# A change to a kernel

A Trainium2 kernel in raw Bass. Each change is traced through the code before it is run; then its result is given, and at the end why.

## The inputs

From the reference program:

~~~python
D_MODEL = 1024
BATCH = 1
SEQ = 512
DEPTH = 2
GRID_W = 64
CTX_LEN = 256
HEAD_DIM = 64
A_HEADS = D_MODEL // 128
A_KV_HEADS = A_HEADS // 4
A_GROUP = A_HEADS // A_KV_HEADS
B_HEADS = D_MODEL // 256
B_VDIM = 2 * HEAD_DIM
A_WIDTH = A_HEADS * HEAD_DIM
B_WIDTH = B_HEADS * B_VDIM
D_MIX = A_WIDTH + B_WIDTH
A_Q = A_HEADS * HEAD_DIM
A_KV = A_KV_HEADS * HEAD_DIM
B_QK = B_HEADS * 2 * HEAD_DIM
B_V = B_HEADS * B_VDIM
COL_SIZES = (A_Q, A_KV, A_KV, B_QK, B_QK, B_V)
D_IN = sum(COL_SIZES)
D_FF = ((8 * D_MODEL // 3 + 127) // 128) * 128
CONV_W = 3
Q_BLOCK = 128
ROPE_THETA = 10000.0
EPS = 1e-6
kernel_name = "hybrid_gqa_diffattn_convffn_dit"
_drawn_inputs = setup_inputs
def setup_inputs(seed: int = 0) -> dict:
    key = jax.random.key(seed)
    ks = jax.random.split(key, 24)
    f32 = jnp.float32
    nrm = lambda k, shape, s: jax.random.normal(k, shape, f32) * s
    return {
        "x": nrm(ks[0], (BATCH, SEQ, D_MODEL), 1.0),
        "c": nrm(ks[1], (BATCH, D_MODEL), 1.0),
        "ctx": nrm(ks[2], (BATCH, CTX_LEN, D_MODEL), 1.0),
        "c_ctx": nrm(ks[3], (D_MODEL,), 1.0),
        "w_ada": nrm(ks[4], (DEPTH, D_MODEL, 6 * D_MODEL), 0.3 * D_MODEL ** -0.5),
        "b_ada": nrm(ks[5], (DEPTH, 6 * D_MODEL), 0.02),
        "g_attn": 1.0 + nrm(ks[6], (DEPTH, D_MODEL), 0.02),
        "w_in": nrm(ks[7], (DEPTH, D_MODEL, D_IN), D_MODEL ** -0.5),
        "g_qa": 1.0 + nrm(ks[8], (DEPTH, HEAD_DIM), 0.02),
        "g_ka": 1.0 + nrm(ks[9], (DEPTH, HEAD_DIM), 0.02),
        "lam_q1": nrm(ks[10], (DEPTH, HEAD_DIM), 0.1),
        "lam_k1": nrm(ks[11], (DEPTH, HEAD_DIM), 0.1),
        "lam_q2": nrm(ks[12], (DEPTH, HEAD_DIM), 0.1),
        "lam_k2": nrm(ks[13], (DEPTH, HEAD_DIM), 0.1),
        "g_sub": 1.0 + nrm(ks[14], (DEPTH, B_VDIM), 0.02),
        "w_o": nrm(ks[15], (DEPTH, D_MIX, D_MODEL), D_MIX ** -0.5),
        "g_ffn": 1.0 + nrm(ks[16], (DEPTH, D_MODEL), 0.02),
        "w_up": nrm(ks[17], (DEPTH, D_MODEL, 2 * D_FF), D_MODEL ** -0.5),
        "conv_w": nrm(ks[18], (DEPTH, CONV_W, 2 * D_FF), CONV_W ** -0.5),
        "conv_b": nrm(ks[19], (DEPTH, 2 * D_FF), 0.02),
        "w_down": nrm(ks[20], (DEPTH, D_FF, D_MODEL), D_FF ** -0.5),
        "g_final": 1.0 + nrm(ks[21], (D_MODEL,), 0.02),
    }
def setup_inputs(seed=0):
    import zlib
    import numpy as np
    out = dict(_drawn_inputs(seed))
    spreads = {}
    factors = {'g_attn': 8.0,
     'g_qa': 8.0,
     'g_ka': 8.0,
     'lam_q1': 8.0,
     'lam_k1': 8.0,
     'lam_q2': 4.483,
     'lam_k2': 3.747,
     'g_sub': 8.0,
     'g_ffn': 8.0,
     'conv_b': 8.0,
     'g_final': 2.742}
    for name, (base, spread) in spreads.items():
        noise = np.random.default_rng([zlib.crc32(name.encode()), seed]).standard_normal(out[name].shape)
        drawn = base * np.exp(spread * noise) if base else spread * noise
        out[name] = __import__('jax').numpy.asarray(drawn.astype(out[name].dtype))
    for name, factor in factors.items():
        out[name] = (out[name] * factor).astype(out[name].dtype)
    return out
~~~

## The kernel

This version passes the check below. Parts that the changes do not touch are left out, as marked.

~~~python
import math
from contextlib import ExitStack
import concourse.bass as bass
from concourse import mybir
D = 1024
DEPTH = 2
SEQ, CTX = 512, 256
TOK = SEQ + CTX
GRID_W = 64
P = 128
HD = 64
KT = D // P
A_HEADS, A_KV, B_HEADS = D // 128, D // 512, D // 256
FF_TILES = ((8 * D // 3 + 127) // 128)
EPS = 1e-6
SCALE = HD ** -0.5
N_ADA = 6 * KT
UNIT = 1024
PARTS = [8, 8, FF_TILES - 16]
IN_TILES = 3 * A_HEADS // 4 + 3 * B_HEADS
FIRST_TILES = 2
B_TILE = 6
HEAD_ROWS = 2 * (B_TILE - 1)
LAYER_UNITS = IN_TILES + KT + 2 * FF_TILES + len(PARTS) * KT
N_UNITS = DEPTH * LAYER_UNITS
RAW, RING = 2, 4
PROBS = 8
TURNS = 2
K_STEP = {0: 2, 1: 4}
FIRST_ADA = 2 * KT
FIRST_GROUP = 4
# ... lines 32 to 37 stand in the diff
S_GATTN = S_BADA + DEPTH * N_ADA
S_GFFN = S_GATTN + DEPTH * KT
S_GFIN = S_GFFN + DEPTH * KT
S_CONV = S_GFIN + KT
S_GSUB = S_CONV + DEPTH * 2 * FF_TILES * 4
S_GQ = S_GSUB + DEPTH
S_GK = S_GQ + DEPTH
S_SEL = S_GK + DEPTH
S_C = S_SEL + 5 * HEAD_ROWS
S_END = S_C + 2 * KT
LAM_COLS = DEPTH * 4 * HD
def token_groups(l):
    return [(0, SEQ), (SEQ, TOK)] if l < DEPTH - 1 else [(0, SEQ)]
def unit0(l):
    return l * LAYER_UNITS
def in_unit(l, u):
    return unit0(l) + u
def wo_unit(l):
    return unit0(l) + IN_TILES
def up_unit(l, part):
    return wo_unit(l) + KT + sum(2 * n + KT for n in PARTS[:part])
def down_unit(l, part):
    return up_unit(l, part) + 2 * PARTS[part]
def bank_of(c):
    return 2 * ((c % LAYER_UNITS - IN_TILES) % 4)
def unit_runs(a, b):
    runs = []
    while a < b:
        n = (b - a) // RING
        runs.append((a, RING, n) if n else (a, b - a, 1))
        a += runs[-1][1] * runs[-1][2]
    return runs
def evac_index(n):
    l, r = divmod(n, LAYER_UNITS)
    return l * (LAYER_UNITS - IN_TILES) + r - IN_TILES
# ... lines 73 to 80 left out
def mixing_plan(l, counts):
# ... lines 82 to 89 left out
    for g, j, half in a_order:
        t0 = groups[g][0] + half * 256
        items.append(dict(kind="A", g=g, j=j, t0=t0, t1=t0 + 256, lanes=4))
# ... lines 93 to 116 left out
    for y in units:
        u = y["u"]
        if u < B_TILE:
            at = [-20 + u] * 3
        else:
            w = windows[(u - B_TILE) // 3]
            at = spread(*w, 4)[(u - B_TILE) % 3:][:1] * 3
            step = (w[1] - w[0]) / 3
            at = [w[0] + step * ((u - B_TILE) % 3 + f) for f in (0, .5, 1)]
        y["at"] = at
        y["P"], y["EV"] = [], []
        y["width"] = y["groups"][-1][1]
    def project(y):
        u = y["u"]
        y["slices"] = []
        for g, (t0, t1) in enumerate(y["groups"]):
# ... lines 133 to 136 left out
            else:
                n = K_STEP[g]
                ks = [range(k, k + n) for k in range(0, KT, n)]
                pos = spread(y["at"][g], y["at"][g + 1], len(ks))
                for k, at in zip(ks, pos):
# ... lines 142 to 145 left out
                    p = op("PE", "P", (t1 - t0) / 2250 * 3 * n + .01, at, need, y=y, g=g, bank=at_bank, ks=k,
# ... lines 147 to 150 left out
            ev = op("ACT", "EV", .62 if g == 0 else .4, y["at"][g + 1] - .3, [p] + (raw or []), y=y, g=g, bank=at_bank,
# ... lines 152 to 154 left out
            if u < B_TILE and y["what"] != "v":
# ... lines 156 to 158 left out
                sq = op("ACT", "SQ", .62 if g == 0 else .4, y["at"][g + 1] - .25, [p] + older, y=y, g=g, bank=at_bank,
# ... lines 160 to 162 left out
    def rope(y):
        u = y["u"]
        before = rope_free.get(u < 12)
        y["temps"] = None
        if u >= 12 and not before:
            y["temps"] = [it for it in items if it["kind"] == "A"][-1]["S"][-1]
        pos = y["at"][1]
# ... lines 170 to 174 left out
    def split(y, need, wide):
        u = y["u"]
        pos = y["at"][2]
        y["HI"] = op("ACT", "HI", .85 if wide else .62, pos, need, y=y)
        y["LO"] = op("DVE", "LO", 1. if wide else .7, pos + .05, [y["HI"]], y=y)
    def weights(c):
# ... lines 181 to 183 left out
        x["WH"] = op("ACT", "WH", 1.06, y["at"][-1] - .5, [y["P"][-1]], c=c, P=y["P"][-1])
        x["WL"] = op("POOL", "WL", 2.45, y["at"][-1] - .5, [x["WH"]], c=c, WH=x["WH"])
# ... lines 186 to 188 left out
    for u in range(B_TILE):
# ... lines 190 to 192 left out
        if y["what"] != "v":
            rope(y)
            y["place"] = len(normed)
            y["ST"] = op("PE", "ST", 1.3 * y["width"] / TOK, y["at"][1] + 1.2,
# ... lines 197 to 219 left out
    def turn_values(y, banks, us0):
        y["VT"], y["VH"], y["VL"] = [], [], []
        for n, (k0, k1) in enumerate([(0, 4), (4, 6)]):
            before = dict(bank.get(banks[n], {}))
            vt = op("PE", "VT", .11 * (k1 - k0), y["at"][2] + .02 * n, y["EV"] + list(before.values()), y=y, n=n, k0=k0, k1=k1,
                    bank=banks[n], before=before)
            vh = op("ACT", "VH", .62 if n == 0 else .4, y["at"][2], [vt], y=y, n=n, VT=vt, k0=k0, k1=k1, bank=banks[n])
            vl = op("DVE", "VL", .68 if n == 0 else .42, y["at"][2], [vh], y=y, n=n, VH=vh, k0=k0, k1=k1, bank=banks[n])
# ... lines 228 to 257 left out
    def home(y):
# ... lines 259 to 261 left out
        elif b == 1:
            last = [it for it in items if it["kind"] == "A" and it["j"] == 2][-1]
# ... lines 264 to 268 left out
    def attention(it):
# ... lines 270 to 285 left out
        for qi, qt in enumerate(it["qt"]):
            at = n - 1 + (qi + .2) / nq
# ... lines 288 to 293 left out
            s = op("PE", "S", 1.15 if wide else .45, at, need, it=it, qt=qt, qi=qi, pair=n_pair, before=prev_pair, front=front)
            s["EX"], s["MX"], s["RC"] = [], [], []
            for m in range(2):
                sid = 2 * n_pair + m
                r = sid % 8
                mx = op("DVE", "MX", .95 if wide else .42, at - .5, [s] + rs_user.get(r, []), sid=sid, S=s, m=m, it=it)
# ... lines 300 to 309 left out
                ex = op("ACT", "EX", 1.12 if wide else .58, at - .5, need, sid=sid, S=s, m=m, it=it, lane=lane,
                        MX=mx, tmp=n_pair % 2, tmp_before=ptmp_user.get(n_pair % 2, [None])[0] if B and m else None)
                rcp = op("DVE", "RC", .17, at - .45, [ex] + ri_user.get(r, []), sid=sid, EX=ex,
# ... lines 313 to 316 left out
                if not B:
                    ps = op("POOL", "PS", 1.42 if wide else .65, at - .4, [rcp], it=it, lane=lane, r=r, RC=rcp, CB=None)
# ... lines 319 to 321 left out
                elif m == 1:
                    cb = op("DVE", "CB", 1.45 if wide else .75, at - .4, [rcp, s["RC"][0]], S=s, it=it, sid=sid, lane=lane,
                            RC=rcp, tmp=n_pair % 2)
                    ptmp_user[n_pair % 2] = [cb]
                    ps = op("POOL", "PS", 1.42 if wide else .65, at - .35, [cb], it=it, lane=lane, r=(sid - 1) % 8,
# ... lines 327 to 339 left out
        for j, kt in enumerate(it["kt"]):
# ... lines 341 to 355 left out
            if j == 0:
                need += [prev_item["done"]] if prev_item else plan["FM"]
# ... lines 358 to 368 left out
        it["done"] = it["OC"]
        if not B:
            it["OA"] = op("DVE", "OA", .68, n + .9, [it["OC"]], it=it)
            it["done"] = it["OA"]
# ... lines 373 to 426 left out
def backbone(nc, x_in, cc_in, small_in, lam_in, tab_in, sel_in, first_in, ada_in, w_in, out, x_spill):
# ... lines 428 to 434 left out
    KB = 1024
    R_X = base
    R_H = R_X + 32 * KB
    R_QKV = R_H + 48 * KB
    R_O = R_QKV + 54 * KB
    R_W = R_O + 24 * KB
    R_TAB = R_W + 40 * KB
    R_SMALL = R_TAB + 4 * KB
    at = [R_SMALL]
    def place(name, shape, dt, offset):
        return nc.alloc_sbuf_tensor_at(name, shape, dt, offset=offset)
    def small(name, shape, dt=f32):
# ... lines 447 to 449 left out
        a = place(name, shape, dt, at[0])
        at[0] += -(-n // 32) * 32
# ... lines 452 to 462 left out
    a_sq = [place(f"a_sq{i}", [P, TOK], f32, R_X + (12 + 3 * i) * KB) for i in range(2)]
    sel_rows = place("sel_rows", [HEAD_ROWS, 5, P], f32, R_X + 18 * KB)
    head_r = place("head_r", [HEAD_ROWS, TOK], f32, R_X + 20 * KB + 512)
    b_home = [36, 12, 36, 12]
    kb_hi = [place(f"kb_hi{b}", [P, TOK], f32r, R_QKV + (b_home[b] + 0) * KB) for b in range(B_HEADS)]
    kb_lo = [place(f"kb_lo{b}", [P, TOK], f32r, R_QKV + (b_home[b] + 3) * KB) for b in range(B_HEADS)]
    qb_hi = [place(f"qb_hi{b}", [P, TOK], f32r, R_QKV + (b_home[b] + 6) * KB) for b in range(B_HEADS)]
    qb_lo = [place(f"qb_lo{b}", [P, TOK], f32r, R_QKV + (b_home[b] + 9) * KB) for b in range(B_HEADS)]
    vb_hi = [place(f"vb_hi{b}", [P, TOK // P, P], f32r, R_QKV + (b_home[b] + 12) * KB) for b in range(B_HEADS)]
    vb_lo = [place(f"vb_lo{b}", [P, TOK // P, P], f32r, R_QKV + (b_home[b] + 15) * KB) for b in range(B_HEADS)]
    ptmp = [place(f"ptmp{i}", [P, TOK], f32, R_QKV + (30 + 3 * i) * KB) for i in range(2)]
    b_raw = [place(f"b_raw{i}", [P, TOK], f32, R_O + (18 + 3 * i) * KB) for i in range(2)]
    rope_at = [R_O + 12 * KB, R_QKV]
    straight = [place(f"straight{i}", [P, SEQ], f32, rope_at[i]) for i in range(2)]
    swapped = [place(f"swapped{i}", [P, SEQ], f32, rope_at[i] + 2 * KB) for i in range(2)]
    c_bc = place("c_bc", [P, 2, D], f32, R_X + 24 * KB)
    sqsum = place("sqsum", [P, TOK], f32, R_QKV + 48 * KB)
    h_hi = place("h_hi", [P, KT, TOK], f32r, R_H)
    h_lo = place("h_lo", [P, KT, TOK], f32r, R_H + 24 * KB)
    y_sb = place("y_sb", [P, KT, SEQ], f32, R_H)
    osq = place("osq", [P, 2, TOK], f32, R_QKV + 48 * KB)
    oh = place("oh", [P, KT, TOK], f32r, R_QKV)
    ol = place("ol", [P, KT, TOK], f32r, R_QKV + 24 * KB)
    a_hi = place("a_hi", [P, 8, TOK], f32r, R_QKV)
    a_lo = place("a_lo", [P, 8, TOK], f32r, R_QKV + 24 * KB)
    o_sb = place("o_sb", [P, KT, TOK], f32, R_O)
    conv_g = place("conv_g", [P, TOK], f32, R_O)
    conv_v = place("conv_v", [P, TOK], f32, R_O + 3 * KB)
    sqt = place("sqt", [P, 2, TOK], f32, R_O)
    ht = place("ht", [P, 2, TOK], f32, R_O + 6 * KB)
    ada_first = place("ada_first", [P, FIRST_ADA, D], f32, R_H)
    mod_row = place("mod_row", [2, FIRST_ADA * P], f32, R_QKV + 20 * KB)
    ada_b = [place(f"ada_b{i}", [P, D], f32, R_O + (14 + 4 * i) * KB) for i in range(2)]
    ada_junk = place("ada_junk", [P, D], bf16, R_O + 12 * KB)
    ada_lead = [place(f"ada_lead{i}", [P, D], f32, R_QKV + (28 + 4 * i) * KB) for i in range(2)]
    junk_lead = place("junk_lead", [P, D], bf16, R_O + 16 * KB)
    ada_mid = place("ada_mid", [P, MID_SLOTS, D], f32, R_H)
    lamv = place("lamv", [P, DEPTH, 4, HD], f32, R_O)
    w_raw = place("w_raw", [P, RAW, UNIT], f32, R_W)
    w_hi = place("w_hi", [P, RING, UNIT], f32r, R_W + 8 * KB)
    w_lo = place("w_lo", [P, RING, UNIT], f32r, R_W + 24 * KB)
    tabs = place("tabs", [P, 2, SEQ], f32, R_TAB)
    sm = small("sm", [P, S_END])
    mod = small("mod", [P, 2, DEPTH * N_ADA])
    ada_sum = small("ada_sum", [P, 2, 4])
    gs1 = small("gs1", [P, 2, KT])
    gs2 = small("gs2", [P, 2, KT])
    silu_cols = small("silu_cols", [P, KT, 2])
    eps = small("eps", [P, 1])
    zero = small("zero", [P, 1])
    act_scrap = small("act_scrap", [P, 1])
    lamw = small("lamw", [P, 4])
    nlam = small("nlam", [P, DEPTH])
    gsub = small("gsub", [P, DEPTH])
    gq_scaled = small("gq_scaled", [P, DEPTH])
    nb = small("nb", [P, 8])
    rs = small("rs", [P, 8])
    ri = small("ri", [P, 8])
# ... lines 521 to 526 stand in the diff
            return ada_lead[c % 2], c_bc, junk_lead
        return ada_b[c % 2], c_bc, ada_junk
    def raw_of(y):
        return a_raw[y["u"]] if y["u"] < B_TILE else b_raw[y["u"] % 2]
    def halves_of(y):
        u = y["u"]
        if u == 0:
            return ka_hi, ka_lo
        if u < B_TILE:
            return qa_hi[u - FIRST_TILES], qa_lo[u - FIRST_TILES]
        b = (u - B_TILE) // 3
        return (kb_hi[b], kb_lo[b]) if y["what"] == "k" else (qb_hi[b], qb_lo[b])
    ident = sm[:, S_IDENT:S_IDENT + P]
    ones = sm[:, S_ONES:S_ONES + P]
    ctx = ExitStack()
    with ctx:
        ps = ctx.enter_context(nc.psum_tensor("ps", [P, 8, 512], f32))
        def sem(name):
            return ctx.enter_context(nc.semaphore(name))
        small_loaded = sem("small_loaded")
        x_loaded = sem("x_loaded")
        c_loaded = sem("c_loaded")
        c_ready = sem("c_ready")
        silu_cols_done = sem("silu_cols_done")
        mod_row_done = sem("mod_row_done")
        mod_row_copied = sem("mod_row_copied")
        first_mod_done = sem("first_mod_done")
        ada_loaded = [sem("ada_loaded0"), sem("ada_loaded1")]
        first_ada_loaded = [sem(f"first_ada_loaded{i}") for i in range(FIRST_ADA // FIRST_GROUP)]
        ada_used = sem("ada_used")
        w_loaded = [sem("w_loaded0"), sem("w_loaded1")]
        w_hi_done = sem("w_hi_done")
        w_lo_done = sem("w_lo_done")
        unit_done = sem("unit_done")
        proj_done = sem("proj_done")
        proj_copied = sem("proj_copied")
        squared = sem("squared")
        swapped_done = sem("swapped_done")
# ... lines 565 to 579 left out
        mid_loaded = [sem(f"mid_loaded{i}") for i in range((MID_END - MID_ADA) // ADA_GROUP)]
# ... lines 581 to 618 left out
        class Steps:
            def __init__(self, eng, s):
                self.eng, self.s, self.n, self.i, self.per, self.k = eng, s, 0, 0, 0, 0
            def mark(self, ins):
                self.k += 1
                ins.then_inc(self.s, 1)
            def wait(self):
                self.eng.wait_ge(self.s, self.i * self.per + (self.n + self.k))
            def __call__(self, ins):
                self.mark(ins)
# ... lines 629 to 645 left out
        def wait_output(e, it):
            if it["kind"] == "A":
# ... lines 648 to 674 left out
        def _(sp):
# ... lines 676 to 679 left out
            def load_ada(c, i=0, first=False):
                if not first:
                    sp.wait_ge(ada_used, 4 * i + (c - 1))
                sp.dma_start(ada_place(c, i)[0][:, :], ada_in[4 * i + c, :, :]).then_inc(ada_loaded[c % 2], 16)
            def load_c(dst=c_bc):
                sp.dma_start(dst[:, :, :].rearrange("p a k -> p (a k)"),
                             cc_in.partition_broadcast(P)).then_inc(c_loaded, 16)
# ... lines 687 to 724 left out
            def load_mid(g):
                first = g * ADA_GROUP
                b = slice(first % MID_SLOTS, first % MID_SLOTS + ADA_GROUP)
                a = slice(MID_ADA + first, MID_ADA + first + ADA_GROUP)
                if first >= MID_SLOTS:
                    sp.wait_ge(ada_used, MID_ADA + first + ADA_GROUP - MID_SLOTS)
                sp.dma_start(ada_mid[:, b, :], ada_in[a, :, :].rearrange("a p k -> p a k")).then_inc(mid_loaded[g], 16)
            sp.wait_ge(proj_done, plans[0]["units"][-1]["P"][-1]["no"])
            n_mid = (MID_END - MID_ADA) // ADA_GROUP
            for g in range(MID_SLOTS // ADA_GROUP):
# ... lines 735 to 737 left out
            for d in range(RAW, KT):
                load_unit(wo_unit(0) + RING + d)
                if d < RAW + n_mid - MID_SLOTS // ADA_GROUP:
                    load_mid(MID_SLOTS // ADA_GROUP + d - RAW)
# ... lines 742 to 766 left out
        def _(pool):
# ... lines 768 to 780 left out
            def mixing(plan):
                for x in plan["order"]["POOL"]:
                    if x["kind"] == "WL":
                        split_unit(x["c"])
                    elif x["kind"] == "R1":
# ... lines 786 to 790 left out
                        elif y["temps"]:
                            for done in scores_done:
                                pool.wait_ge(done, y["temps"]["no"])
                        nc.gpsimd.tensor_tensor(straight[home][:, :], raw_of(y)[:, 0:SEQ], tabs[:, 0, :], ALU.mult) \
                            .then_inc(straight_done, 1)
                    elif x["kind"] == "R2":
# ... lines 797 to 799 left out
                        nc.gpsimd.tensor_tensor(swapped[home][:, :], swapped[home][:, :], tabs[:, 1, :], ALU.mult) \
                            .then_inc(swapped_scaled, 1)
                    else:
# ... lines 803 to 809 left out
                        nc.gpsimd.tensor_tensor(buf, buf, ri[:, r:r + 1].broadcast_to([P, k]),
                                                ALU.mult).then_inc(scaled_done, 1)
# ... lines 812 to 818 left out
        def _(pe):
# ... lines 820 to 851 left out
            def mixing(plan):
# ... lines 853 to 939 left out
                def values(x):
# ... lines 941 to 950 left out
                    if it["kind"] == "A":
# ... lines 952 to 1093 left out
        def _(act):
            A = nc.scalar.activation
            step = Steps(act, act_step)
            def unit_hi(c, i=0):
# ... lines 1098 to 1100 left out
                A(w_hi[:, c % RING, :], w_raw[:, c % RAW, :], ACT.Copy).then_inc(w_hi_done, 1)
            def stats_sd(s, cols, width, n):
# ... lines 1103 to 1108 left out
                A(n_sd[:, 0:cols], ps[:, 5, 0:cols], ACT.Sqrt, bias=eps[:, :], scale=1.0 / width).then_inc(sd_done, 1)
            def norm_hi(j):
# ... lines 1111 to 1114 left out
                stats_sd(("norm", j), n_tiles(groups), D, j)
                if j == len(norms) - 1:
                    return
                if j == 0:
                    for n in range(RAW, RING):
                        unit_hi(n)
                    for g in range(FIRST_ADA // FIRST_GROUP):
                        act.wait_ge(mod_row_done, g + 1)
                        width = FIRST_GROUP * P
                        A(mod_row[:, g * width:(g + 1) * width], ps[0:2, g, 0:width], ACT.Copy) \
                            .then_inc(mod_row_copied, 1)
                for k in range(KT):
                    for g, (t0, t1) in enumerate(groups):
                        n = hs + k * len(groups) + g
                        act.wait_ge(ht_done, n + 1)
                        A(h_hi[:, k, t0:t1], ht[:, k % 2, t0:t1], ACT.Identity,
                          bias=mod[:, g, l * N_ADA + sh + k:l * N_ADA + sh + k + 1]).then_inc(h_hi_done, 1)
            def sqrt_table():
                A(act_scrap[:, :], sm[:, 0:1], ACT.Sqrt)
            def square_x(d, j, groups, i=0):
                T = groups[-1][1]
                n = KT * j + d
                if not (isinstance(i, int) and n < 2):
                    act.wait_ge(sqsum_done, 4 * i + (n - 1))
                A(sqt[:, d % 2, 0:T], x_sb[:, 4 * i + d, 0:T], ACT.Square).then_inc(sq_done, 1)
            def mixing(plan):
                l, units = plan["l"], plan["units"]
                def evacuate(x):
# ... lines 1143 to 1151 left out
                    if y["what"] == "v" or (y["what"] == "k" and y["u"] >= B_TILE):
                        ins = A(dst, src, ACT.Copy)
                    elif y["u"] >= B_TILE:
                        ins = A(dst, src, ACT.Copy, scale=SCALE)
                    else:
                        gain = gq_scaled[:, l:l + 1] if y["what"] == "q" else sm[:, S_GK + l:S_GK + l + 1]
                        ins = A(dst, src, ACT.Identity, bias=zero[:, :], scale=gain)
                    ins.then_inc(proj_copied, 1)
                def square(x):
# ... lines 1161 to 1165 left out
                    A(a_sq[x["place"] % 2][:, t0:t1], ps[:, x["bank"], 0:t1 - t0], ACT.Square).then_inc(squared, 1)
                def high(x):
                    y = x["y"]
                    n = y["width"]
                    if y["u"] < B_TILE:
                        act.wait_ge(head_normed, y["FM"]["no"])
                        if y["u"] >= 4 and l == 0:
                            act.wait_ge(ada_used, 3 * KT)
# ... lines 1174 to 1177 left out
                    A(halves_of(y)[0][:, 0:n], raw_of(y)[:, 0:n], ACT.Copy).then_inc(qk_hi_done, 1)
# ... lines 1179 to 1188 left out
                def values_hi(x):
# ... lines 1190 to 1193 left out
                    if y["u"] < B_TILE:
                        ins = A(va[:, k0:k1, :, 0, :], src.rearrange("p (k m d) -> p k m d", m=2, d=HD), ACT.Copy)
                    else:
                        wait_home(y)
                        ins = A(vb_hi[(y["u"] - B_TILE) // 3][:, k0:k1, :], src.rearrange("p (k d) -> p k d", d=P), ACT.Copy)
                    ins.then_inc(v_hi_done, 1)
                def exponentials(x):
# ... lines 1201 to 1217 left out
                    A(dst, src, ACT.Exp, bias=nb[:, sid % 8:sid % 8 + 1],
                      accum_out=rs[:, sid % 8:sid % 8 + 1]).then_inc(exp_done, 1)
                def turned_hi(x):
# ... lines 1221 to 1225 left out
                    elif l == 0:
                        act.wait_ge(ada_used, 3 * KT)
                    A(pt_hi[tid % TURNS][:, 0:n], ps[:, 4 + tid % TURNS, 0:n], ACT.Copy).then_inc(pt_hi_done, 1)
                def output(x):
                    it, n = x["it"], x["it"]["cols"]
                    act.wait_ge(pv_done, x["V"]["no"])
                    if it["kind"] == "A":
                        r = slice(HD * (it["j"] % 2), HD * (it["j"] % 2) + HD)
                        dst = o_sb[r, it["j"] // 2:it["j"] // 2 + 3:2, it["t0"]:it["t1"]]
                        A(dst, ps[0:HD, 6, 0:n].rearrange("p (m t) -> p m t", m=2), ACT.Copy).then_inc(o_copied, 1)
                    else:
# ... lines 1237 to 1240 left out
                        A(o_sb[:, 4 + it["j"], it["t0"]:it["t1"]], ps[:, 6, 0:n], ACT.Copy).then_inc(o_copied, 1)
                for x in plan["order"]["ACT"]:
# ... lines 1243 to 1245 left out
                    elif kind == "SD":
                        act.wait_ge(head_ss_done, last_no(plan["ST"]))
                        src = ps[0:HEAD_ROWS, 4:6, :].rearrange("p a b -> p (a b)")[:, 0:TOK]
                        A(head_r[:, :], src, ACT.Sqrt, bias=eps[0:HEAD_ROWS, :], scale=1.0 / HD).then_inc(head_sd_done, 1)
# ... lines 1250 to 1262 left out
                        output(x)
            act.wait_ge(small_loaded, 32)
            A(silu_cols[:, :, :].rearrange("p k s -> p (k s)"), sm[:, S_C:S_C + 2 * KT], ACT.Silu) \
                .then_inc(silu_cols_done, 1)
            act.wait_ge(lam_sum, 1)
            A(lamw[:, :], lamw[:, :], ACT.Exp).then_inc(lam_exp, 1)
            sqrt_table()
            act.wait_ge(x_loaded, 16)
            for d in range(KT):
                square_x(d, 0, norms[0])
            for n in range(RAW):
                unit_hi(n)
            norm_hi(0)
            act.wait_ge(c_loaded, 16)
            A(c_bc[:, :, :], c_bc[:, :, :], ACT.Silu).then_inc(c_ready, 1)
            for l in range(DEPTH):
                groups = token_groups(l)
                T = groups[-1][1]
                mixing(plans[l])
                last_item = plans[l]["items"][-1]
                act.wait_ge(pv_done, last_item["V"][-1]["no"])
                if l == 0:
                    act.dma_start(x_sb[:, :, :], x_in).then_inc(x_loaded, 16)
                else:
                    act.wait_ge(x_spilled, 16)
                    act.dma_start(x_sb[:, :, 0:SEQ], x_spill).then_inc(x_loaded, 16)
                def output_hi(k):
                    for g, (t0, t1) in enumerate(groups):
                        A(oh[:, k, t0:t1], o_sb[:, k, t0:t1], ACT.Copy).then_inc(o_hi_done, 1)
                sqrt_table()
                act.wait_ge(o_copied, last_item["OC"]["no"])
                for b in range(B_HEADS):
                    if b >= 2:
                        act.wait_ge(ss_done, 1 + (B_HEADS + 2) * l + b - 1)
                    A(osq[:, b % 2, 0:T], o_sb[:, 4 + b, 0:T], ACT.Square).then_inc(osq_done, 1)
# ... lines 1298 to 1311 stand in the diff
                    square_x(d, 2 * l + 1, groups)
                norm_hi(2 * l + 1)
                for part, n in enumerate(PARTS):
                    pair0 = l * FF_TILES + sum(PARTS[:part])
                    A(act_scrap[:, :], sm[:, 0:1], ACT.Silu)
                    def pairs(i, part=part, pair0=pair0, groups=groups, T=T, l=l):
                        for half in range(2):
                            for gv, buf in enumerate((conv_g, conv_v)):
                                c = up_unit(l, part) + 2 * half + gv
                                wcol = S_CONV + (l * 2 * FF_TILES + gv * FF_TILES + sum(PARTS[:part]) + half) * 4
                                wait_unit(act, c, i)
                                act.wait_ge(a_lo_done, 2 * i + (pair0 + half + 1))
                                for g, (t0, t1) in enumerate(groups):
                                    ins = A(buf[:, t0:t1], ps[:, bank_of(c) + g, 0:t1 - t0], ACT.Identity,
                                            bias=sm[:, bass.ds(8 * i + (wcol + 3), 1)],
                                            scale=sm[:, bass.ds(8 * i + (wcol + 1), 1)])
                                ins.then_inc(conv_started, 1)
                                unit_hi(c + RING, i)
                            act.wait_ge(bank_read, 4 * i + (evac_index(up_unit(l, part) + 2 * half) + 1))
                            A(conv_g[:, 0:T], conv_g[:, 0:T], ACT.Silu).then_inc(silu_done, 1)
                            act.wait_ge(prod_done, 2 * i + (pair0 + half + 1))
                            A(a_hi[:, 2 * i + half, 0:T], conv_g[:, 0:T], ACT.Copy).then_inc(a_hi_done, 1)
                    step.loop(n // 2, 0, pairs)
                    last_part = part == len(PARTS) - 1
                    if last_part:
                        sqrt_table()
                    for d in range(KT):
                        c = down_unit(l, part) + d
                        if c + RING < N_UNITS:
                            unit_hi(c + RING)
                        if last_part:
                            act.wait_ge(bank_read, evac_index(c) + 1)
                            square_x(d, 2 * l + 2, norms[2 * l + 2])
                if l == 0:
                    act.wait_ge(bank_read, evac_index(down_unit(0, len(PARTS) - 1) + KT - 1) + 1)
                    act.dma_start(x_spill, x_sb[:, :, 0:SEQ]).then_inc(x_spilled, 16)
                norm_hi(2 * l + 2)
                if l == 0:
                    act.wait_ge(x_spilled, 16)
            for k in range(KT):
                act.wait_ge(y_done, k + 1)
                act.dma_start(out[:, k, :], y_sb[:, k, :]).then_inc(stored, 16)
            act.wait_ge(stored, 16 * KT)
        @block.vector
        def _(dve):
            V = nc.vector
            step = Steps(dve, dve_step)
            def ada_tile(c, streams, i, dst):
                buf, silu_c, junk = ada_place(c, i)
                if isinstance(i, int) and MID_ADA <= c < MID_END:
                    dve.wait_ge(mid_loaded[(c - MID_ADA) // ADA_GROUP], 16)
                    w = ada_mid[:, (c - MID_ADA) % MID_SLOTS, :]
                else:
                    loads = c - FIRST_ADA if c < MID_ADA else c - FIRST_ADA - (MID_END - MID_ADA)
                    dve.wait_ge(ada_loaded[c % 2], 32 * i + 16 * (loads // 2 + 1))
                    w = buf[:, :]
                if not isinstance(i, int) or c > 0:
                    dve.wait_ge(ada_used, 4 * i + c)
                for s in range(streams):
                    ins = V.tensor_tensor_reduce(junk[:, :], w, silu_c[:, s, :], 1.0, 0.0, ALU.mult, ALU.add,
                                                 dst(s))
                    if s == streams - 1:
                        ins.then_inc(ada_used, 1)
                    else:
                        step(ins)
# ... lines 1377 to 1382 stand in the diff
                    step(V.tensor_tensor(mod[:, s, a:b], mod[:, s, a:b], sm[:, S_BADA + a:S_BADA + b], ALU.add))
            def first_modulation():
                dve.wait_ge(first_mod_done, FIRST_ADA // FIRST_GROUP)
                for s in range(2):
                    src = ps[:, 4, 0:2 * FIRST_ADA].rearrange("p (c s) -> p c s", s=2)[:, :, s]
                    step(V.tensor_tensor(mod[:, s, 0:FIRST_ADA], src, sm[:, S_BADA:S_BADA + FIRST_ADA], ALU.add))
                V.memset(zero[:, :], 0.0).then_inc(ada_used, FIRST_ADA)
                norm_gains(gs1, KT, S_GATTN)
            def norm_gains(gs, scale_at, gain, streams=2):
                for s in range(streams):
                    step(V.scalar_tensor_tensor(gs[:, s, :], mod[:, s, scale_at:scale_at + KT], 1.0,
                                                sm[:, gain:gain + KT], ALU.add, ALU.mult))
            def stats_scales(s, cols, banks_of):
                no = stat_index(s) + 1
                dve.wait_ge(sd_done, no)
                V.reciprocal(n_r[:, 0:cols], n_sd[:, 0:cols]).then_inc(scales_done, 1)
            def add_squares(d, j, groups, i=0):
                T = groups[-1][1]
                dve.wait_ge(sq_done, 4 * i + (KT * j + d + 1))
                if not (isinstance(i, int) and d == 0):
                    dve.wait_ge(sqsum_done, KT * j + d)
                    V.tensor_tensor(sqsum[:, 0:T], sqsum[:, 0:T], sqt[:, d % 2, 0:T], ALU.add).then_inc(sqsum_done, 1)
                else:
                    V.tensor_copy(sqsum[:, 0:T], sqt[:, d % 2, 0:T]).then_inc(sqsum_done, 1)
            def norm(j):
                groups = norms[j]
                s = ("norm", j)
                nt = n_tiles(groups)
                _, hs = norm_counts(j)
                l = j // 2
                gs = gs1 if j % 2 == 0 else gs2
                sh = 0 if j % 2 == 0 else 3 * KT
                final = j == len(norms) - 1
                stats_scales(s, nt, None)
                if j == 0:
                    first_modulation()
                def lo(k, g):
                    t0, t1 = groups[g]
                    dve.wait_ge(h_hi_done, hs + k * len(groups) + g + 1)
                    V.scalar_tensor_tensor(h_lo[:, k, t0:t1], ht[:, k % 2, t0:t1], mod[:, g, l * N_ADA + sh + k:l * N_ADA + sh + k + 1],
                                           h_hi[:, k, t0:t1].bitcast(f32), ALU.add, ALU.subtract).then_inc(h_lo_done, 1)
                dve.wait_ge(spread_done, stat_base(s) + nt)
                for k in range(KT):
                    for g, (t0, t1) in enumerate(groups):
                        scale = sm[:, S_GFIN + k:S_GFIN + k + 1] if final else gs[:, g, k:k + 1]
                        if final:
                            dst, done = y_sb[:, k, t0:t1], y_done
                        else:
                            dst, done = ht[:, k % 2, t0:t1], ht_done
                            if k >= 2:
                                dve.wait_ge(h_lo_done, hs + (k - 2) * len(groups) + g + 1)
                        V.scalar_tensor_tensor(dst, x_sb[:, k, t0:t1], scale, ps[:, 6 + g, 0:t1 - t0],
                                               ALU.mult, ALU.mult).then_inc(done, 1)
# ... lines 1436 to 1441 left out
            def mixing(plan):
                l, units = plan["l"], plan["units"]
                def swap(x):
# ... lines 1445 to 1448 left out
                    elif y["temps"]:
                        for done in scores_done:
                            dve.wait_ge(done, y["temps"]["no"])
                    V.stream_shuffle(swapped[y["u"] >= 12][:, :], raw_of(y)[:, 0:SEQ],
                                     list(range(16, 32)) + list(range(16))).then_inc(swapped_done, 1)
                def roped(x):
# ... lines 1455 to 1458 left out
                    V.tensor_tensor(raw_of(y)[:, 0:SEQ], straight[home][:, :], swapped[home][:, :], ALU.add) \
                        .then_inc(roped_done, 1)
                def normed(x):
# ... lines 1462 to 1465 left out
                    for g, (t0, t1) in enumerate(y["groups"]):
                        ins = V.tensor_tensor(raw_of(y)[:, t0:t1], raw_of(y)[:, t0:t1],
                                              ps[:, y["SP"]["banks"][g], 0:t1 - t0], ALU.mult)
                    ins.then_inc(head_normed, 1)
# ... lines 1470 to 1501 left out
                def combine(x):
# ... lines 1503 to 1506 left out
                    step(V.tensor_scalar(rl[:, c], ri[:, c], nlam[:, l:l + 1], rs[:, first], ALU.mult, ALU.mult))
                    buf = p_sb[:, it["slots"][x["lane"]], 0:k]
                    V.scalar_tensor_tensor(buf, ptmp[x["tmp"]][:, 0:k], rl[:, c], buf, ALU.mult, ALU.add) \
# ... lines 1510 to 1516 left out
                def output_add(x):
# ... lines 1518 to 1521 left out
                    V.tensor_tensor(dst, ps[HD:P, 6, 0:n].rearrange("p (m t) -> p m t", m=2), dst, ALU.add) \
                        .then_inc(o_added, 1)
                for x in plan["order"]["DVE"]:
                    kind = x["kind"]
                    if kind == "ada":
                        if x["c"] == 2 * KT:
                            dve.wait_ge(c_ready, 1)
                        ada_straight(x["c"], x["c"] + 1)
# ... lines 1530 to 1548 left out
                    elif kind == "LOT":
                        turned_lo(x)
                    else:
                        output_add(x)
            step.mark(V.memset(eps[:, :], EPS))
            V.memset(zero[:, :], 0.0).then_inc(a_lo_done, 1)
            dve.wait_ge(small_loaded, 32)
            for l in range(DEPTH):
                for n in range(2):
                    step(V.tensor_tensor_reduce(ht[:, 0, 0:HD],
                                                lamv[:, l, 2 * n, :], lamv[:, l, 2 * n + 1, :], 1.0, 0.0,
                                                ALU.mult, ALU.add, lamw[:, 2 * l + n:2 * l + n + 1]))
            V.tensor_scalar(gsub[:, 0:1], sm[:, S_GSUB:S_GSUB + 1], 1.0 - LAM_INIT[0], None, ALU.mult) \
                .then_inc(lam_sum, 1)
            step(V.tensor_scalar(gsub[:, 1:2], sm[:, S_GSUB + 1:S_GSUB + 2], 1.0 - LAM_INIT[1], None, ALU.mult))
            step(V.tensor_scalar(gq_scaled[:, :], sm[:, S_GQ:S_GQ + DEPTH], SCALE, None, ALU.mult))
            dve.wait_ge(lam_exp, 1)
            for l in range(DEPTH):
                step(V.tensor_tensor(nlam[:, l:l + 1], lamw[:, 2 * l + 1:2 * l + 2], lamw[:, 2 * l:2 * l + 1],
                                     ALU.subtract))
                step(V.tensor_scalar(nlam[:, l:l + 1], nlam[:, l:l + 1], -LAM_INIT[l], None, ALU.add))
            for d in range(KT):
                add_squares(d, 0, norms[0])
            norm(0)
            for l in range(DEPTH):
                groups = token_groups(l)
                T = groups[-1][1]
                nt = n_tiles(groups)
                mixing(plans[l])
                s = ("sub", l)
                def o_lo(k):
                    for g, (t0, t1) in enumerate(groups):
                        dve.wait_ge(o_hi_done, sub_oh[l] + k * len(groups) + g + 1)
                        V.tensor_tensor(ol[:, k, t0:t1], o_sb[:, k, t0:t1], oh[:, k, t0:t1].bitcast(f32),
                                        ALU.subtract).then_inc(o_lo_done, 1)
# ... lines 1584 to 1590 stand in the diff
                                                     ps[:, 6 + g, 0:t1 - t0], ALU.mult, ALU.mult)
                    ins.then_inc(o_normed, 1)
                    if b >= 1:
                        o_lo(4 + b - 1)
                o_lo(KT - 1)
                def update(c, gate, x_col):
                    wait_unit(dve, c)
                    for g, (t0, t1) in enumerate(groups):
                        xs = x_sb[:, x_col, t0:t1]
                        ins = V.scalar_tensor_tensor(xs, ps[:, bank_of(c) + g, 0:t1 - t0],
                                                     mod[:, g, l * N_ADA + gate + x_col:l * N_ADA + gate + x_col + 1],
                                                     xs, ALU.mult, ALU.add)
                    ins.then_inc(bank_read, 1)
# ... lines 1604 to 1619 stand in the diff
                    ada0 = 5 * KT + 2 * sum(PARTS[:part]) + (KT if part else 0)
                    def pairs(i, part=part, pair0=pair0, l=l, groups=groups, T=T, ada0=ada0):
                        for half in range(2):
                            for gv, buf in enumerate((conv_g, conv_v)):
                                c = up_unit(l, part) + 2 * half + gv
                                wcol = S_CONV + (l * 2 * FF_TILES + gv * FF_TILES + sum(PARTS[:part]) + half) * 4
                                dve.wait_ge(conv_started, 4 * i + (2 * (pair0 + half) + gv + 1))
                                for tap in range(2):
                                    w = wcol + 2 * tap
                                    for g, (t0, t1) in enumerate(groups):
                                        dst = buf[:, t0 + 1:t1] if tap == 0 else buf[:, t0:t1 - 1]
                                        n_ = t1 - t0
                                        src = ps[:, bank_of(c) + g, 0:n_ - 1] if tap == 0 else \
                                            ps[:, bank_of(c) + g, 1:n_]
                                        ins = V.scalar_tensor_tensor(dst, src, sm[:, bass.ds(8 * i + w, 1)], dst,
                                                                     ALU.mult, ALU.add)
                                        if tap == 0 or g < len(groups) - 1:
                                            step.mark(ins)
                                    if tap == 0:
                                        step.wait()
                                ins.then_inc(bank_read, 1)
                            dve.wait_ge(silu_done, 2 * i + (pair0 + half + 1))
                            dve.wait_ge(bank_read, 4 * i + (evac_index(c) + 1))
                            V.tensor_tensor(conv_g[:, 0:T], conv_g[:, 0:T], conv_v[:, 0:T], ALU.mult) \
                                .then_inc(prod_done, 1)
                            dve.wait_ge(a_hi_done, 2 * i + (pair0 + half + 1))
                            V.tensor_tensor(a_lo[:, 2 * i + half, 0:T], conv_g[:, 0:T],
                                            a_hi[:, 2 * i + half, 0:T].bitcast(f32), ALU.subtract).then_inc(a_lo_done, 1)
                            if l == 0:
                                for j in range(2):
                                    a = ada0 + 2 * half + j
                                    ada_tile(a, 2 if part == 0 else 1, i,
                                             lambda s: ada_sum[:, s, 2 * half + j:2 * half + j + 1])
                        if l == 0:
                            dve.wait_ge(ada_used, 4 * i + (ada0 + 4))
                            for s in range(2 if part == 0 else 1):
                                step(V.tensor_copy(mod[:, s, bass.ds(4 * i + ada0, 4)], ada_sum[:, s, :]))
# ... lines 1657 to 1659 left out
                    step.loop(n // 2, per, pairs)
                    if l == 0 and part == 0:
                        add_bias(5 * KT, N_ADA)
                    for d in range(KT):
                        c = down_unit(l, part) + d
                        update(c, 5 * KT, d)
                        if l == 0 and part == 0:
                            ada_straight(ada0 + 2 * n + d, ada0 + 2 * n + d + 1)
                        if part == len(PARTS) - 1:
                            add_squares(d, 2 * l + 2, norms[2 * l + 2])
                            if l == 0 and d % 2 == 1:
                                ada_straight(ada0 + 2 * n + d // 2, ada0 + 2 * n + d // 2 + 1, streams=1)
                if l == 0:
                    add_bias(N_ADA, N_ADA + 2 * KT)
                    add_bias(N_ADA + 2 * KT, 2 * N_ADA, streams=1)
                    norm_gains(gs1, N_ADA + KT, S_GATTN + KT)
                    norm_gains(gs2, N_ADA + 4 * KT, S_GFFN + KT, streams=1)
                norm(2 * l + 2)
_OUT_SHAPE = (P, KT, SEQ)
def kernel(x, c, ctx, c_ctx, w_ada, b_ada, g_attn, w_in, g_qa, g_ka, lam_q1, lam_k1, lam_q2, lam_k2,
# ... lines 1680 to 1706 left out
    sm[:, S_GATTN:S_GFFN] = feature_cols(g_attn).reshape(P, -1)
    sm[:, S_GFFN:S_GFIN] = feature_cols(g_ffn).reshape(P, -1)
# ... lines 1709 to 1723 left out
    ada = np.ascontiguousarray(np.asarray(w_ada).transpose(0, 2, 1).reshape(DEPTH * N_ADA, P, D))
# ... lines 1725 to 1754 left out
    return y.transpose(1, 0, 2).reshape(D, SEQ).T.reshape(1, SEQ, D)
~~~

## The check

Each version is built for the chip and then run in the instruction-level simulator with its race detector on. The run must end, and the outputs must be finite and agree with the reference within bounds. A version can fail by a data race, a semaphore race, a deadlock, NaN or inf, wrong values, a read of memory that it has not written, or a refusal by the build. The simulator fills memory that was never written with NaN and refuses most reads of bytes that still belong to an earlier tile.

## Change 1, to the kernel above

~~~diff
--- before.py
+++ after.py
@@ -32,6 +32,7 @@
 ADA_GROUP = 2
 MID_ADA, MID_END = 3 * KT, 5 * KT
 MID_SLOTS = 12
+MID_EARLY = 8
 LAM_INIT = [0.8 - 0.6 * math.exp(-0.3 * l) for l in range(DEPTH)]
 S_IDENT, S_ONES = 0, 128
 S_BADA = 256
@@ -521,6 +522,7 @@
     rl = small("rl", [P, 8])
     n_sd = small("n_sd", [P, 24])
     n_r = small("n_r", [P, 24])
+    print("SBUF END", at[0], nc.sbuf_usable_end)
     assert at[0] <= nc.sbuf_usable_end, (at[0], nc.sbuf_usable_end)
     def ada_place(c, i=0):
         if isinstance(i, int) and c < 3 * KT:
@@ -1298,14 +1300,14 @@
                     if b >= 1:
                         output_hi(b - 1)
                 output_hi(B_HEADS - 1)
+                if l == 0:
+                    act.wait_ge(c_loaded, 32)
+                    A(c_bc[:, :, :], c_bc[:, :, :], ACT.Silu).then_inc(c_ready, 1)
+                    sqrt_table()
                 stats_sd(("sub", l), B_HEADS * n_tiles(groups), B_HEADS * 32, l)
                 for k in range(4, KT):
                     act.wait_ge(o_normed, sub_sq[l] + k - 3)
                     output_hi(k)
-                if l == 0:
-                    act.wait_ge(c_loaded, 32)
-                    A(c_bc[:, :, :], c_bc[:, :, :], ACT.Silu).then_inc(c_ready, 1)
-                    sqrt_table()
                 for d in range(KT):
                     act.wait_ge(bank_read, evac_index(wo_unit(l) + d) + 1)
                     unit_hi(wo_unit(l) + d + RING)
@@ -1377,6 +1379,15 @@
             def ada_straight(a, b, streams=2):
                 for c in range(a, b):
                     ada_tile(c, streams, 0, lambda s: mod[:, s, c:c + 1])
+            def ada_stream(c, s):
+                dve.wait_ge(mid_loaded[(c - MID_ADA) // ADA_GROUP], 16)
+                dve.wait_ge(ada_used, c)
+                ins = V.tensor_tensor_reduce(ada_junk[:, :], ada_mid[:, (c - MID_ADA) % MID_SLOTS, :], c_bc[:, s, :],
+                                             1.0, 0.0, ALU.mult, ALU.add, mod[:, s, c:c + 1])
+                if s == 1:
+                    ins.then_inc(ada_used, 1)
+                else:
+                    step(ins)
             def add_bias(a, b, streams=2):
                 dve.wait_ge(ada_used, b)
                 for s in range(streams):
@@ -1584,7 +1595,11 @@
                 for k in range(4):
                     o_lo(k)
                 stats_scales(s, B_HEADS * nt, None)
+                if l == 0:
+                    dve.wait_ge(c_ready, 2)
                 for b in range(B_HEADS):
+                    if l == 0:
+                        ada_stream(MID_ADA + b // 2, b % 2)
                     dve.wait_ge(spread_done, stat_base(s) + (b + 1) * nt)
                     for g, (t0, t1) in enumerate(groups):
                         ins = V.scalar_tensor_tensor(o_sb[:, 4 + b, t0:t1], o_sb[:, 4 + b, t0:t1], gsub[:, l:l + 1],
@@ -1604,16 +1619,17 @@
                 dve.wait_ge(x_loaded, 16 * (l + 2))
                 if l == 0:
                     add_bias(2 * KT, 3 * KT)
+                    ada_straight(MID_ADA + 2, MID_ADA + MID_EARLY)
                 for d in range(KT):
                     update(wo_unit(l) + d, 2 * KT, d)
+                    if l == 0:
+                        done = MID_ADA + MID_EARLY + 2 * d
+                        if done < MID_END:
+                            ada_straight(done, done + 2)
+                        if done + 2 == MID_END:
+                            add_bias(3 * KT, 5 * KT)
+                            norm_gains(gs2, 4 * KT, S_GFFN)
                     add_squares(d, 2 * l + 1, groups)
-                    if l == 0:
-                        if d == 0:
-                            dve.wait_ge(c_ready, 2)
-                        ada_straight(MID_ADA + 2 * d, MID_ADA + 2 * d + 2)
-                if l == 0:
-                    add_bias(3 * KT, 5 * KT)
-                    norm_gains(gs2, 4 * KT, S_GFFN)
                 norm(2 * l + 1)
                 for part, n in enumerate(PARTS):
                     pair0 = l * FF_TILES + sum(PARTS[:part])
~~~

### Trace

1. The hunks, in the diff's order.
 - `MID_EARLY = 8` is a new constant.
 - A `print` of the SBUF end is added, which touches no device memory.
 - ACT: the second `c_bc` Silu with its `c_loaded` 32 wait, `c_ready` increment and `sqrt_table()` moves from after `output_hi(4..7)` to before `stats_sd(("sub", 0))`.
 - DVE: `ada_stream(c, s)` is new. It reads `ada_mid` and `c_bc`, writes `ada_junk` and one `mod` column, and increments `ada_used` when s is 1.
 - DVE: the sub-norm loop over `b` gains a `c_ready` 2 wait and one `ada_stream` per trip.
 - DVE: the w_o loop runs tiles 26..31 before the loop, tiles 32..39 in trips 0..3, and moves the bias and `gs2` into trip 3.

2. Constants: KT = 8, so MID_ADA = 24, MID_END = 40, MID_SLOTS = 12, and MID_ADA + MID_EARLY = 32. The `b` loop calls (24,0), (24,1), (25,0), (25,1). Then `ada_straight(26, 32)` runs. Trips give done = 32, 34, 36, 38, and at d = 3, done + 2 = 40 calls `add_bias(24, 40)`. Each tile from 24 to 39 is covered once, with both streams.

3. Does `ada_used` count up without a gap? Tile 24 waits for 24, which is the count after tiles 0..23. The s = 1 call makes it 25, tile 25 makes it 26, and `ada_straight(26, ...)` starts with a wait for 26. `add_bias(24, 40)` waits for 40. `add_bias(2 * KT, 3 * KT)` waits for 24, already met. The count holds.

4. Can the mid loads deadlock? Groups 0..5 fill slots 0..11, tiles 24..35. Group 6 (first = 12) waits for `ada_used` 24 + 12 + 2 - 12 = 26, and group 7 waits for 28. In SP order they follow `load_unit(wo_unit(0) + 6)` and `load_unit(wo_unit(0) + 7)`. Their `w_raw` slots should free after `unit_hi` of wo+4 and wo+5, which ACT runs after `bank_read` for updates 0 and 1 (the wait inside `load_unit` is left out). Tiles 36 and 37 are wanted at d = 2 and 38 and 39 at d = 3, both after `update(d)`. The updates that free the slots precede the tiles that need the loads, so no cycle shows in the printed lines.

5. Does the moved Silu close a cycle? ACT now increments `c_ready` before `stats_sd`. DVE waits first for `sd_done` in `stats_scales`, then for `c_ready` 2, so the DVE wait is met by an earlier ACT instruction. The SP line that issues the second `load_c`, and what it waits for, is left out, so `c_loaded` 32 cannot be judged further. `sqrt_table()` follows the Silu, so the Sqrt of `stats_sd` has its table again.

6. Where are the new operands? `ada_mid` is R_H + 0..48 KiB, and `c_bc` is R_X + 24..32 KiB. `ada_junk` is `place("ada_junk", [P, D], bf16, R_O + 12 * KB)`, 1024 × 2 bytes, so R_O + 12..14 KiB. `o_sb` is `place("o_sb", [P, KT, TOK], f32, R_O)`, with 768 × 4 = 3 KiB per k. Row k = 4 is therefore R_O + 12..15 KiB. The junk covers exactly `o_sb[:, 4, 0:512]`, which is token group 0 of the first B head.

7. Is `o_sb[:, 4]` dead when the first junk is written? Trip b = 0 calls `ada_stream(24, 0)` and then reads `o_sb[:, 4 + b, t0:t1]` as input of the sub-norm's `scalar_tensor_tensor`. The head's output is live there: ACT put it there in `output`, and its only other reader so far, the Square into `osq`, completed before `sd_done`. So the junk products, bf16 pairs seen as fp32, replace 512 columns of head 0 before they are normed. Values are wrong on every schedule, whatever else happens.

8. Is any access also unordered? After b = 0, the norm's last instruction increments `o_normed`. That frees ACT at `act.wait_ge(o_normed, sub_sq[l] + k - 3)` for k = 4, and `output_hi(4)` reads `o_sb[:, 4, 0:512]`. DVE meanwhile enters b = 1 and issues `ada_stream(24, 1)`. Its waits are `mid_loaded[0]` at 16, already met, and `ada_used` at 24, already met. Neither has anything to do with `o_hi_done`. It writes `ada_junk`, the same 2 KiB, while ACT may be reading them. The wait on `o_hi_done` for row 4 comes only in `o_lo(4)`, at the end of trip 1, after the junk write. Nothing orders the ACT read against the DVE write in either direction: a data race.

9. A second pair in the same trip: the (24,1) instruction increments `ada_used` only, and DVE does not wait for 25 before `o_lo(4)` reads `o_sb[:, 4]`. The architecture overview in the Trainium skill says engines run in parallel and synchronise only through semaphores; its VectorE page adds that the drain does not make a same-engine read-after-write safe. So this pair lacks a wait too, though operations stand between.

10. Do later calls meet rows in use? Trip 2 writes junk after `o_lo(4)` waited for `o_hi_done`, so ACT has finished row 4 by then. Trips 2 and 3 norm rows 6 and 7 at R_O + 18 KiB and up, clear of the junk. `ada_straight(26, 32)` comes after `o_lo(KT - 1)`, when `o_sb` is dead. `sqt` (R_O + 0..6) and `ht` (6..12) do not meet the junk, so the tiles now run beside `square_x` are clear.

11. Is the instruction otherwise legal? `tensor_tensor_reduce` has the operand forms of `ada_tile`, all in SBUF, starting at partition 0. The `mod` columns 24 and 25 are read only after `add_bias`. The operands raise no refusal.

12. Weighing: the overwrite in step 7 is certain but shows only when outputs are compared. The unordered ACT read and DVE write of R_O + 12..14 KiB in trip 1 is present on every schedule, and a race detector meets it during the run, before the comparison. The forecast is a data race on `o_sb[:, 4]` against `ada_junk`, with wrong values behind it.

Verdict before the run: it fails with a data race (chance of passing: 3 in 100).

### Result

The version read memory that it had not written, or went out of bounds.

~~~text
RuntimeError: Attempt to read data for sbuf tensor o_sb_118 (id: 75) accessed memory that's potentially conflicting with
  - ada_junk_127 (line 446, 
~~~

## Trying a fix

Step 7 found it. The message, cut after `(line 446, `, names `o_sb_118` as read and `ada_junk_127` as the conflicting owner. `ada_stream` needs dead junk bytes; R_QKV + 51..53 KiB, in the second half of `osq`, is free once `sd_done` is met, while all of `o_sb` is live.

~~~diff
--- before.py
+++ after.py
@@ -483,4 +483,5 @@
     y_sb = place("y_sb", [P, KT, SEQ], f32, R_H)
     osq = place("osq", [P, 2, TOK], f32, R_QKV + 48 * KB)
+    junk_sub = place("junk_sub", [P, D], bf16, R_QKV + 51 * KB)
     oh = place("oh", [P, KT, TOK], f32r, R_QKV)
     ol = place("ol", [P, KT, TOK], f32r, R_QKV + 24 * KB)
@@ -1383,5 +1384,5 @@
                 dve.wait_ge(mid_loaded[(c - MID_ADA) // ADA_GROUP], 16)
                 dve.wait_ge(ada_used, c)
-                ins = V.tensor_tensor_reduce(ada_junk[:, :], ada_mid[:, (c - MID_ADA) % MID_SLOTS, :], c_bc[:, s, :],
+                ins = V.tensor_tensor_reduce(junk_sub[:, :], ada_mid[:, (c - MID_ADA) % MID_SLOTS, :], c_bc[:, s, :],
                                              1.0, 0.0, ALU.mult, ALU.add, mod[:, s, c:c + 1])
                 if s == 1:
~~~

The junk now clears `o_sb`, `oh`, `ol` and `sqsum`, and no space is added. Its first write follows `sd_done`, which likely implies that the tensor engine has read all of `osq`. Tiles from 26 on keep `ada_junk`, written only after `o_lo(KT - 1)`. The remaining risks are a left-out wait in `stats_sd`, a left-out user of those bytes, and the place of the second `load_c` in the SP order. A pass is likely. Chance of passing: 83 in 100.

The patched version passed the check.

The run confirms that moving the stream's junk out of `o_sb` clears the refusal; the patched version was not run on a chip. It cures the fault and gives up no overlap. The try's "all of `o_sb` is live" is false: rows 0..3 are dead after the `o_lo(k)` loop. That `sd_done` frees `osq` rests on left-out lines of `stats_sd` and of the tensor engine's block. No other printed place needs mending.

## Why change 1 failed

The check's text states the deciding rule: the simulator refuses most reads of bytes that still belong to an earlier tile.

In the kernel before the change, tiles `MID_ADA` to `MID_END - 1` used the same junk only inside the w_o loop, after `o_lo(KT - 1)`, when `o_sb` was dead. A chip would be harmed (not run): by the code, products replace head values before they are normed.

The trace in hindsight. Steps 6 and 7 reached the overlap and the first bad read; step 12 went wrong. It said the overwrite "is certain but shows only when outputs are compared". That was assumed without applying the check's own sentence on reads of an earlier tile's bytes, which turns the trip-0 norm read into a stop during the run.

The order also decides: that read stands in trip 0, whereas the race of step 8 needs `ada_stream(24, 1)` in trip 1. Ranking by which is met first puts the refused read ahead.

Step 8's unordered ACT read against the DVE junk write follows from the printed waits, but no run shows it. The patched version has neither it nor the unwaited pair of step 9, since the stream no longer writes any `o_sb` byte. The byte ranges, the `ada_used` counts and the mid-load groups recount correctly.

To carry over. When a change moves an instruction earlier, compare the bytes of its scratch output with every tensor placed over them that is still to be read before it is written again. Under this check, most later reads through the other name, with no new write of those bytes through that name before them, are refused at once, before any comparison of values.
